# A change to a kernel

A Trainium2 kernel in raw Bass. Each change is traced through the code before it is run; then its result is given, and at the end why.

## The inputs

From the reference program:

~~~python
D_MODEL = 2048
BATCH = 1
SEQ = 1024
DEPTH = 2
DEC_BATCH = 8
DEC_SEQ = 1
PAST_LEN = 8192
PAGE_SIZE = 128
N_A_LAYERS = DEPTH // 2
N_B_LAYERS = DEPTH - N_A_LAYERS
LRU_WIDTH = D_MODEL
LRU_BLOCKS = 8
LRU_BLOCK_W = LRU_WIDTH // LRU_BLOCKS
CONV_W = 4
LRU_C = 8.0
HEAD_DIM = 64
N_Q_HEADS = D_MODEL // HEAD_DIM
N_KV_HEADS = 8
GROUP = N_Q_HEADS // N_KV_HEADS
ATT_WIDTH = N_Q_HEADS * HEAD_DIM
KV_WIDTH = N_KV_HEADS * HEAD_DIM
WINDOW = 128
BLOCK = WINDOW
N_BUCKETS = 32
MAX_DISTANCE = 128
RMS_EPS = 1e-6
NEG_INF = -1e30
kernel_name = "yoco_rglru_swa_sink_decoder_step"
_drawn_inputs = setup_inputs
def setup_inputs(seed: int = 0) -> dict:
    key = jax.random.key(seed)
    ks = jax.random.split(key, 32)
    def nrm(k, shape, scale):
        return jax.random.normal(k, shape, jnp.float32) * scale
    win_rows = min(WINDOW, PAST_LEN)
    u = jax.random.uniform(ks[10], (N_A_LAYERS, LRU_WIDTH), jnp.float32, 0.9, 0.999)
    s = u ** (1.0 / LRU_C)
    a_lambda = jnp.log(s) - jnp.log1p(-s)
    return {
        "x_prompt": nrm(ks[0], (BATCH, SEQ, D_MODEL), 1.0),
        "x_sample": nrm(ks[1], (DEC_BATCH, DEC_SEQ, D_MODEL), 1.0),
        "state_conv": nrm(ks[2], (N_A_LAYERS, DEC_BATCH, CONV_W - 1, LRU_WIDTH), 1.0),
        "state_h": nrm(ks[3], (N_A_LAYERS, DEC_BATCH, LRU_WIDTH), 0.5),
        "cache_k": nrm(ks[4], (DEC_BATCH, win_rows, N_KV_HEADS, HEAD_DIM), 1.0),
        "cache_v": nrm(ks[5], (DEC_BATCH, win_rows, N_KV_HEADS, HEAD_DIM), 1.0),
        "a_norm_pre": 1.0 + nrm(ks[6], (N_A_LAYERS, D_MODEL), 0.05),
        "a_norm_post": 1.0 + nrm(ks[7], (N_A_LAYERS, D_MODEL), 0.05),
        "a_w_in": nrm(ks[8], (N_A_LAYERS, D_MODEL, 2 * LRU_WIDTH), D_MODEL ** -0.5),
        "a_conv_w": nrm(ks[9], (N_A_LAYERS, CONV_W, LRU_WIDTH), CONV_W ** -0.5),
        "a_conv_b": nrm(ks[11], (N_A_LAYERS, LRU_WIDTH), 0.02),
        "a_w_r": nrm(ks[12], (N_A_LAYERS, LRU_BLOCKS, LRU_BLOCK_W, LRU_BLOCK_W), LRU_BLOCK_W ** -0.5),
        "a_b_r": nrm(ks[13], (N_A_LAYERS, LRU_WIDTH), 0.02),
        "a_w_i": nrm(ks[14], (N_A_LAYERS, LRU_BLOCKS, LRU_BLOCK_W, LRU_BLOCK_W), LRU_BLOCK_W ** -0.5),
        "a_b_i": nrm(ks[15], (N_A_LAYERS, LRU_WIDTH), 0.02),
        "a_lambda": a_lambda,
        "a_w_out": nrm(ks[16], (N_A_LAYERS, LRU_WIDTH, D_MODEL), LRU_WIDTH ** -0.5),
        "kv_norm": 1.0 + nrm(ks[17], (D_MODEL,), 0.05),
        "w_kv": nrm(ks[18], (D_MODEL, 2 * KV_WIDTH), D_MODEL ** -0.5),
        "b_norm_pre": 1.0 + nrm(ks[19], (N_B_LAYERS, D_MODEL), 0.05),
        "b_norm_post": 1.0 + nrm(ks[20], (N_B_LAYERS, D_MODEL), 0.05),
        "b_w_qg": nrm(ks[21], (N_B_LAYERS, D_MODEL, 2 * ATT_WIDTH), D_MODEL ** -0.5),
        "b_sinks": nrm(ks[22], (N_B_LAYERS, N_Q_HEADS), 1.0),
        "b_w_out": nrm(ks[23], (N_B_LAYERS, ATT_WIDTH, D_MODEL), ATT_WIDTH ** -0.5),
        "rel_bias_table": nrm(ks[24], (N_BUCKETS, N_Q_HEADS), 0.5),
    }
def setup_inputs(seed=0):
    import zlib
    import numpy as np
    out = dict(_drawn_inputs(seed))
    spreads = {}
    factors = {'a_b_r': 8.0, 'a_b_i': 7.35, 'b_sinks': 7.483}
    for name, (base, spread) in spreads.items():
        noise = np.random.default_rng([zlib.crc32(name.encode()), seed]).standard_normal(out[name].shape)
        drawn = base * np.exp(spread * noise) if base else spread * noise
        out[name] = __import__('jax').numpy.asarray(drawn.astype(out[name].dtype))
    for name, factor in factors.items():
        out[name] = (out[name] * factor).astype(out[name].dtype)
    return out
~~~

## The kernel

This version passes the check below. Parts that the changes do not touch are left out, as marked.

~~~python
from contextlib import ExitStack
import concourse.bass as bass
import concourse.mybir as mybir
import numpy as np
F32 = mybir.dt.float32
F32R = mybir.dt.float32r
ALU = mybir.AluOpType
ACT = mybir.ActivationFunctionType
AXX = mybir.AxisListType.X
P = 128
D = 2048
SEQ = 1024
NB = 8
NT = SEQ + NB
GROUPS = 3
TG = NT // GROUPS
KT = D // P
QK = 4
NQ = KT // QK
BLK = 128
NBLK = SEQ // BLK
# ... lines 22 to 28 left out
EPS = 1e-6
# ... lines 30 to 33 left out
R_GPRE, R_GPOST, R_CW, R_CB, R_BR, R_BI, R_LAM, R_GKV, R_BPRE, R_BPOST, R_SC, R_SH = 0, 1, 2, 6, 7, 8, 9, 10, 11, 12, 13, 37
NROW = R_SH + NB
NOC = 20
# ... lines 37 to 55 left out
def program(nc, t, ctx):
    def sb(name, shape, dt=F32, where=ctx):
        return where.enter_context(nc.sbuf_tensor(name, shape, dt))
# ... lines 59 to 69 left out
    land = xsp[:, :, :, :].bitcast(F32)
    wsp = sb("wsp", [P, NQ, 2, QK, P], F32R)
    raw = sb("raw", [P, NQ, QK, P])
    rstd = sb("rstd", [P, NT])
    prm = sb("prm", [P, KT, NROW])
# ... lines 75 to 78 left out
    ident = sb("ident", [P, P])
    ones = sb("ones", [P, P])
    warm = sb("warm", [P, 3])
# ... lines 82 to 107 left out
    acc = sb("acc", [P, NT], where=z)
    stg = sb("stg", [P, 4, 2, NT], where=z)
    rows = sb("rows", [NOC, D], where=z)
# ... lines 111 to 124 left out
    qz = sb("qz", [P, NB * 72], where=z)
# ... lines 126 to 128 left out
    fin = stg[:, 2:4].rearrange("p a b n -> p (a b n)")
# ... lines 130 to 133 left out
    ps = ctx.enter_context(nc.psum_tensor("ps", [P, 8, 512], F32))
    SETS = (0, 3)
    OC_BANKS = (2, 5, 6, 7)
    FIRST = [(c, kq) for pair in ((0, 1), (2,), (3,)) for c in ((1, 0, 2) if pair == (3,) else (0, 2, 1)) for kq in pair]
    FIRST_BANK = (0, 3, 6)
    FIRST_DONE = [max(n for n, (c, _) in enumerate(FIRST) if c == m) + 1 for m in range(3)]
    X0, X1 = 6, 7
    S = {n: sem(n) for n in (
        "held const_in par_in tab_in x_in0 x_in1 x_in2 x_turned par_turned x_staged x_squared x_hi x_lo xt_out0 xt_out1 "
        "dve_step act_step bias_mm bias_sb bias_out blk_out root_in root_done diag diag_mm rstd_ready tab_ready raw0 "
        "raw1 raw2 raw3 w_gained w_hi w_split w_used psum_read ri_done r_read i_read i_turned cv_ready conv_hi conv_lo "
        "gs_ready gt_ready w_ready root y_ready y_out0 y_out1 o_sq o_out0 o_out1 acc_ready norm_mm land_in0 land_in1 "
# ... lines 146 to 152 stand in the diff
    CREDIT = NQ
    Q_O1 = 16 * A_ITERS
    Q_O1B = Q_O1 + 64
    Q_B = Q_O1B + 64
    Q_O2 = Q_B + 160
    Q_O2B = Q_O2 + 64
    RAW_O1B = [n * A_ITERS + KT for n in (4, 4, 5, 5)]
    RAW_O2B = [n + KT + 10 * B_ITERS + KT for n in RAW_O1B]
    Q_END = Q_O2B + 64
    C_O1, C_B, C_O2 = Q_O1 // NQ, Q_B // NQ, Q_O2 // NQ
# ... lines 163 to 165 left out
    W_O2 = W_B + 160
    W_O2B = W_O2 + 64
    RA, RB = 640, NT - 640
    HALF = RA // 2
    HEAD, TAIL = ((0, HALF), (HALF, HALF)), ((RA, RB),)
    A_COLS = tuple((g * TG, TG) for g in range(GROUPS))
    B_COLS = HEAD + TAIL
# ... lines 173 to 178 stand in the diff
        eng.wait_ge(s, v)
        eng.sem_inc(S["held"], 1)
    def chunk_done(eng, c):
        eng.wait_ge(S["w_used"], c * NQ + NQ + CREDIT)
    class Chain:
        def __init__(self, eng, s, base=0, per=0, i=0):
            self.eng, self.s, self.base, self.per, self.i, self.n = eng, s, base, per, i, 0
        def step(self, op):
            op.then_inc(self.s, 1)
            self.n += 1
        def wait(self):
            self.eng.wait_ge(self.s, self.i * self.per + (self.base + self.n))
        def link(self, op):
            self.step(op)
            self.wait()
# ... lines 194 to 209 left out
    def _(sp):
        sp.dma_start(ident[:], t["ident"]).then_inc(S["const_in"], 16)
# ... lines 212 to 225 left out
        for n in range(9):
            slot = n % 3
# ... lines 228 to 234 left out
            if n < 8:
                sp.dma_start(xr[:, slot, :], t["x_prompt"][0, n * P:(n + 1) * P, :]).then_inc(S[f"x_in{slot}"], 16)
            else:
                sp.dma_start(xr[0:NB, slot, :], xs).then_inc(S[f"x_in{slot}"], 16)
        sp.dma_start(t["sample_conv"][0, :, 0:2, :], t["state_conv"][0, :, 1:3, :]).then_inc(S["state_out"], 16)
        def quarter(slot, src, split_before):
            sp.wait_ge(S["w_split"], split_before + 1 + CREDIT)
            sp.dma_start(raw[:, slot, :, :], src).then_inc(RAW[slot], 16)
# ... lines 243 to 245 left out
        def lands(kq, used, stored, srcs, n=QK):
# ... lines 247 to 249 left out
            for half, src, cols in srcs:
                sp.dma_start(land[:, kq * QK:kq * QK + n, half, 0:cols],
                             src[kq * QK:kq * QK + n, :, 0:cols].rearrange("k p n -> p k n")).then_inc(LAND[kq], 16)
        def a_loads(i, first):
# ... lines 254 to 259 left out
            for slot, w in ((0, w_r), (1, w_i)):
                sp.wait_ge(S["w_split"], b + 2 * NQ + slot + 1 + CREDIT)
                sp.dma_start(raw[:, slot, :, :].rearrange("p a b -> p (a b)").rearrange("p (k c) -> p k c", k=2),
                             w[bass.ds(i, 1)].rearrange("o p k c -> p (o k) c")).then_inc(RAW[slot], 16)
# ... lines 264 to 284 left out
        for kq in range(NQ):
# ... lines 286 to 288 left out
            for half, src in ((1, x_t), (0, o_t)):
                sp.dma_start(land[:, kq * QK:kq * QK + QK, half, RA:NT], src[kq * QK:kq * QK + QK, :, RA:NT].rearrange("k p n -> p k n"))\
                    .then_inc(LAND[kq], 16)
        def group(i, first):
            b = i * 40 + W_B
            for c, (what, j) in enumerate(B_CHUNKS):
                if what == "q":
                    sp.wait_ge(S["b_used"], i * 4 + j + 1)
                    sp.dma_start(bb[:, j % 2, :, :], bias_blk[bass.ds(i * 8 + j * 2, 2)].rearrange("h q k -> q h k"))\
                        .then_inc(S[f"b_in{j % 2}"], 16)
                if c == 5:
                    if not first:
                        sp.wait_ge(S["smp_dve"], i * 3 - 2)
                    for r0, n, j0 in ((1, P - 1, BLK), (0, 1, 2 * BLK - 1)):
                        sp.dma_start(sbias[:, r0:r0 + n], bias_row[bass.ds(i * NB, NB), j0:j0 + n]
                                     .rearrange("(o h) n -> o h n", o=1).to_broadcast([NB, NB, n]), allow_slow_non_contiguous=True).then_inc(S["smp_b_in"], 16)
# ... lines 305 to 323 left out
                chunk(w_ob, i * 256 + m * P, i * 8 + m * NQ + W_O2)
        with sp.Fori(0, O_ITERS) as i:
            for m in range(2):
                chunk(w_ob, i * 256 + m * P, i * 8 + m * NQ + W_O2B)
        for kq in range(NQ):
            sp.wait_ge(S["fin_turned"], kq * QK + QK)
            for m in range(2):
                sp.wait_ge(S[f"o_out{m}"], 16 + 16 * (3 * O_ITERS + kq * 2 + 2))
# ... lines 332 to 341 stand in the diff
    @block.gpsimd
    def _(pool):
        pool.sem_inc(S["w_split"], CREDIT)
        pool.memset(ones[:], 1.0).then_inc(S["ones_ready"], 1)
        def split(slot, loads, free, count, gain, k0, also=None, gained=None):
            hold(pool, RAW[slot], loads * 16)
            hold(pool, S["w_used"], free + 1 + CREDIT)
            if also is not None:
                hold(pool, S["ri_done"], also + 1)
            hi, lo, w = wsp[:, slot, 0], wsp[:, slot, 1], raw[:, slot]
            if gain is None:
                pool.tensor_copy(hi, w).then_inc(S["w_hi"], 1)
                hold(pool, S["w_hi"], count)
                pool.tensor_tensor(lo, w, hi.bitcast(F32), ALU.subtract).then_inc(S["w_split"], 1)
                return
            for k in range(QK):
                op = pool.tensor_scalar(w[:, k], w[:, k], prm[:, k0 + k, gain:gain + 1], 1.0, ALU.mult, ALU.mult)
            op.then_inc(S["w_gained"], 1)
            hold(pool, S["w_gained"], gained)
            for k in range(QK):
                op = pool.tensor_scalar(hi[:, k], w[:, k], 1.0, 1.0, ALU.mult, ALU.mult)
            op.then_inc(S["w_hi"], 1)
            hold(pool, S["w_hi"], count)
            pool.tensor_tensor(lo, w, hi.bitcast(F32), ALU.subtract).then_inc(S["w_split"], 1)
# ... lines 366 to 376 left out
        def out_phase(loads, qb, own):
            with pool.Fori(0, O_ITERS) as i:
                for m in range(2):
                    for j in range(NQ):
                        split(j, i * 2 + m + 1 + loads[j], i * 8 + m * NQ + j - NQ + qb, i * 8 + m * NQ + j + 1 + own, None, 0)
        def low_parts(done):
            with pool.Fori(0, O_ITERS) as i:
                for m in range(2):
                    for j in range(NQ):
                        hold(pool, S["w_hi2"], i * 8 + m * NQ + j + 1 + done)
# ... lines 387 to 391 left out
        loads = [n + 2 * KT for n in loads]
        def group(i, chunks):
            for c in chunks:
                for j in range(NQ):
                    split(j, i * NBC + c + 1 + loads[j], i * 40 + c * NQ + j - NQ + Q_B, i * 40 + c * NQ + j + 1 + W_O1B,
                          R_GKV if c < 2 else R_BPRE, j * QK, gained=i * 40 + c * NQ + j + 1)
        with pool.Fori(0, B_ITERS) as i:
            group(i, range(NBC))
# ... lines 400 to 405 stand in the diff
        pe.sem_inc(S["ri_done"], 1)
        pe.wait_ge(S["const_in"], 16)
        pe.wait_ge(S["par_in"], 16 * 12)
        for k in range(KT):
            op = pe.transpose(ps[:, X0 + k // 8, (k % 8) * NROW:(k % 8 + 1) * NROW], xr[0:NROW, 2, k * P:(k + 1) * P],
                              ident[0:NROW, 0:NROW])
        op.then_inc(S["x_turned"], 1)
        pe.wait_ge(S["par_turned"], 2)
        def turn_x(n):
            w = P if n < 8 else NB
            pe.wait_ge(S[f"x_in{n % 3}"], 16 * (n // 3 + 1))
            for j in range(NQ):
                if n >= 1:
                    pe.wait_ge(S["x_staged"], (n - 1) * NQ + j + 1)
                for k in range(QK):
                    op = pe.transpose(ps[:, 4 + j, k * P:k * P + w],
                                      xr[0:w, n % 3, (j * QK + k) * P:(j * QK + k + 1) * P], ident[0:w, 0:w])
# ... lines 423 to 437 left out
        def token_rms():
            pe.wait_ge(S["ones_ready"], 1)
            for n in range(9):
# ... lines 441 to 443 left out
                pe.matmul(out, ones[0:w, :], dg[0:w, n % 2, 0:w], start=True, stop=True).then_inc(S["diag_mm"], 1)
        def gemm(c, w0, which, ready, parts=None, slots=range(NQ), order=range(NQ),
                 scored=None, cols=A_COLS):
            b0 = SETS[which]
# ... lines 448 to 451 left out
            pe.wait_ge(S["psum_read"], c + 1)
# ... lines 453 to 511 left out
        def first_chunks(c_base, w_base, ready, third_free):
            for n, (c, kq) in enumerate(FIRST):
                if kq == 0 and c < 2:
                    pe.wait_ge(S["psum_read"], c_base + c + 1)
# ... lines 516 to 527 left out
        def out_chunk(c, w0, which, cols):
            b0 = SETS[which]
            pe.wait_ge(S["psum_read"], c + 1)
# ... lines 531 to 539 left out
        def range_sum(count, cols, bank):
            pe.wait_ge(S["acc_ready"], count)
            for g, (at, w) in enumerate(cols):
                op = pe.matmul(ps[:, bank + g, 0:w], ones[:], acc[:, at:at + w], start=True, stop=True)
            op.then_inc(S["norm_mm"], 1)
# ... lines 545 to 550 left out
        pe.wait_ge(S["psum_read"], C_O1 + 5)
# ... lines 552 to 564 left out
        def opening():
# ... lines 566 to 573 left out
            pe.wait_ge(S["psum_read"], C_B + 1)
            pe.wait_ge(S["x1_lo"], KT)
# ... lines 576 to 580 left out
            for j in range(NQ):
# ... lines 582 to 585 left out
                pe.wait_ge(S["x1_lo"], KT + j * QK + QK)
                products(j, (2,)).then_inc(S["w_used"], 1)
        def scores(i, j, b, bank):
            n = i * 32 + j * NBLK + b
            pe.wait_ge(S["s_read"], n + 1)
            if b == 0:
                pe.wait_ge(S["psum_read"], i * NBC + Q_CHUNK[j] + C_B + 3)
# ... lines 593 to 621 left out
        def turn_kv(i):
            pe.wait_ge(S["psum_read"], i * NBC + C_B + 4)
# ... lines 624 to 631 left out
        def sample_turn(i):
            pe.wait_ge(S["o_read"], i * 32 + 33)
            pe.wait_ge(S["pt_lo"], i * 32 + 33)
            pe.wait_ge(S["smp_k_in"], i * 32 + 32)
            for b in range(NB):
                op = pe.transpose(ps[:, X0 + b // 4, (b % 4) * P:(b % 4 + 1) * P], kcv[:, b, :], ident[:])
            op.then_inc(S["smp_pe"], 1)
        def sample_scores(i):
            pe.wait_ge(S["smp_q"], i * 4 + 4)
            pe.wait_ge(S["smp_act"], i * 4 + 2)
            for b in range(NB):
                op = pe.matmul(ps[0:HD, X0, 0:P], qz[:, b * HD:(b + 1) * HD], kst[:, b, :], start=(b == 0), stop=(b == NB - 1))
            op.then_inc(S["smp_pe"], 1)
        def sample_probs(i):
            hold(pe, S["smp_dve"], i * 3 + 2)
            pe.transpose(ps[:, X0, P:P + HD], sp_, ident[0:HD, 0:HD]).then_inc(S["smp_pe"], 1)
        def sample_mix(i):
            pe.wait_ge(S["smp_act"], i * 4 + 4)
            pe.wait_ge(S["smp_v_in"], i * 32 + 32)
            for b in range(NB):
                op = pe.matmul(ps[:, X1, b * NB:(b + 1) * NB], kcv[:, b, :], spT[:, b * NB:(b + 1) * NB], start=True, stop=True)
            op.then_inc(S["smp_pe"], 1)
        def body(i, first):
# ... lines 655 to 664 left out
            for j, c in enumerate(ATT_AT):
                for b in range(NBLK):
                    at(c * 8 + b + 2, lambda j=j, b=b: turn(i, j, b))
            for j, c in enumerate(ATT_AT):
                bank = SETS[(c + 1) % 2]
                for b in range(NBLK):
                    at(c * 8 + b, lambda j=j, b=b, bank=bank: scores(i, j, b, bank))
            for c in range(NBC):
# ... lines 673 to 676 left out
                if c - 1 in ATT_AT:
                    scored = i * 32 + ATT_AT.index(c - 1) * NBLK + NBLK + 1
                if c == 3:
                    pe.wait_ge(S["kv_ready"], i + 1)
                gemm(i * NBC + c + C_B, i * 40 + c * NQ + W_B, c % 2, None, parts[c], scored=scored, cols=B_COLS)
            sample_mix(i)
        body(0, True)
        with pe.Fori(1, B_ITERS) as i:
            body(i, False)
        def final_turn(k, n):
# ... lines 687 to 698 stand in the diff
        first_chunks(C_O2, W_O2, KT, samples_read)
        out_chunk(3 + C_O2, 3 * NQ + W_O2, 1, HEAD)
        with pe.Fori(2, O_ITERS) as i:
            for m in range(2):
                out_chunk(i * 2 + m + C_O2, i * 8 + m * NQ + W_O2, m, HEAD)
        for m in range(KT):
            out_chunk(m + KT + C_O2, m * NQ + W_O2B, m % 2, TAIL)
            if m == 0:
                range_sum(4, HEAD, X0)
# ... lines 708 to 716 stand in the diff
            act.sem_inc(S[f"x1_out{s}"], 16)
        for n in ("o_out0", "o_out1", "y_out0", "y_out1", "yb_out0", "yb_out1", "fin_out0", "fin_out1"):
            act.sem_inc(S[n], 16)
        act.sem_inc(S["kv_out"], 64)
        act.sem_inc(S["pt_ready"], 1)
        act.sem_inc(S["pt_lo"], 1)
        act.sem_inc(S["r_read"], 1)
        act.sem_inc(S["fin_sb"], 2)
        act.wait_ge(S["x_turned"], 1)
        for n in range(2):
            act.activation(prm[:, n * 8:n * 8 + 8, :].rearrange("p a b -> p (a b)"), ps[:, X0 + n, 0:8 * NROW], ACT.Copy)\
                .then_inc(S["par_turned"], 1)
        act.wait_ge(S["root_in"], 1)
        act.activation(spt[:, 1, :], spt[:, 0, :], ACT.Exp, scale=-1.0).then_inc(S["root_done"], 1)
        for n in range(9):
            w = P if n < 8 else NB
# ... lines 733 to 746 left out
        act.dma_start(bias_row[:, :], rstd[0:NH, 0:BW]).then_inc(S["bias_out"], 16)
# ... lines 748 to 751 left out
        act.activation(sxs[:, 1, 0:8], sxs[:, 0, 0:8], ACT.Sqrt).then_inc(S["root_done"], 1)
        act.activation(sxs[0:NB, 1, 8:9], sxs[0:NB, 0, 8:9], ACT.Sqrt).then_inc(S["root_done"], 1)
        def conv_hi(i, g):
            act.activation(csp[:, g % 2, 0, :, :], cv[:, :, grp(g)], ACT.Copy).then_inc(S["conv_hi"], 1)
# ... lines 756 to 760 left out
        def restage(loaded, cols, quarters, tiles=QK):
            for kq in quarters:
                act.wait_ge(LAND[kq], loaded)
                for k in range(kq * QK, kq * QK + tiles):
                    act.activation(xsp[:, k, 0, 0:cols], land[:, k, 1, 0:cols], ACT.Copy).then_inc(S["stage_hi"], 1)
        A_STEPS = 12
        def recurrent(i, last):
# ... lines 768 to 772 left out
            for g in range(GROUPS):
                for m in range(2):
# ... lines 775 to 778 left out
                    act.activation(hm, ps[:, X0, 0:TG], ACT.Tanh, bias=hbr[:, bass.ds(k, 1)], scale=0.5).then_inc(S["r_read"], 1)
# ... lines 780 to 793 left out
            act.activation(h[:, :, :], h[:, :, :], ACT.Sqrt).then_inc(S["root"], 1)
# ... lines 795 to 797 left out
            if last:
# ... lines 799 to 801 left out
                for m in range(2):
                    act.wait_ge(S["y_ready"], i * 2 + m + 1)
                    act.activation(xsp[:, KT - 2 + m, 0, :], (gs[:], g1)[m], ACT.Copy).then_inc(S["stage_hi"], 1)
# ... lines 805 to 811 left out
        def split_hi(loads, q0, m, j):
            act.wait_ge(RAW[j], 16 * (loads[j] + m + 1))
            act.wait_ge(S["w_used"], m * NQ + j - NQ + q0 + 1 + CREDIT)
            act.activation(wsp[:, j, 0], raw[:, j], ACT.Copy).then_inc(S["w_hi2"], 1)
        def out_read(c_base, done, c, cols, first=None):
            slot = c % 2
# ... lines 818 to 823 left out
            act.wait_ge(S[f"o_out{slot}"], (c + done) // 2 * 16 + 16)
            act.wait_ge(S["o_sq"], c + done + 1)
# ... lines 826 to 828 left out
            op.then_inc(S["psum_read"], 1)
            act.wait_ge(S["psum_read"], c + c_base + 3)
            at, w = cols[0][0], sum(w for _, w in cols)
            act.dma_start(o_t[row, :, at:at + w], stg[:, slot, 0, at:at + w]).then_inc(S[f"o_out{slot}"], 16)
        def first_pass(c_base, done, lo):
            with act.Fori(lo, O_ITERS - 1) as i:
                for m in range(2):
# ... lines 836 to 838 left out
                    act.wait_ge(S["o_sq"], c + done + 1)
# ... lines 840 to 842 left out
                    op.then_inc(S["psum_read"], 1)
                    act.wait_ge(S["psum_read"], c + c_base + 3)
                    act.dma_start(o_t[bass.ds(c, 1), :, 0:RA].rearrange("o p n -> (o p) n"), stg[:, m, 0, 0:RA]).then_inc(S[f"o_out{m}"], 16)
        def head_loads(kq, done, x):
            for m in range(2):
                act.wait_ge(S[f"o_out{m}"], 16 + 16 * (done // 2 + kq * 2 + 2))
            for half, src in ((0, o_t), (1, x)):
                act.dma_start(land[:, kq * QK:kq * QK + QK, half, 0:RA], src[kq * QK:kq * QK + QK, :, 0:RA].rearrange("k p n -> p k n"))\
                    .then_inc(LAND[kq], 16)
        def roots(done, places):
            for n, r in enumerate(places):
                act.wait_ge(S["root_in"], done + n + 1)
                act.activation(r, r, ACT.Sqrt).then_inc(S["root_done"], 1)
        def x1_tile(k, n):
# ... lines 857 to 859 left out
            act.activation(xsp[:, k, 0, at:at + w], x1, ACT.Copy).then_inc(S["x1_hi"], 1)
            if n < KT:
                if k >= 2:
                    act.wait_ge(S["x1_acc"], k - 1)
                act.activation(fin[:, (4 + k % 2) * RA:(5 + k % 2) * RA], x1, ACT.Square).then_inc(S["x1_sq"], 1)
            else:
                if k >= 4:
                    act.wait_ge(S["x1_sum"], k - 3)
                act.activation(stg[:, k // 2 % 2, k % 2, 0:w], x1, ACT.Square).then_inc(S["x1_sq"], 1)
# ... lines 869 to 877 left out
        act.dma_start(t["prompt_conv"][0, 0], rows[0:3, :]).then_inc(S["state_out"], 16)
        act.dma_start(t["sample_conv"][0, :, 2, :], rows[3:11, :]).then_inc(S["state_out"], 16)
        act.dma_start(t["prompt_h"][0], rows[11:12, :]).then_inc(S["state_out"], 16)
        act.dma_start(t["sample_h"][0], rows[12:20, :]).then_inc(S["state_out"], 16)
# ... lines 882 to 911 left out
        def keys_values(i):
            act.wait_ge(S["psum_read"], i * NBC + C_B + 3)
# ... lines 914 to 919 left out
            act.activation(kvo[:, 0, :], ps[:, X1, 3 * P:4 * P], ACT.Copy).then_inc(S["v_hi"], 1)
            act.activation(ol[HD:HD + NB, 0:P], ps[0:NB, 3, 0:P], ACT.Copy)
            act.activation(kvo[:, 1, :], ps[:, 3, P:2 * P], ACT.Copy)
            act.activation(ol[HD:HD + NB, P:2 * P], ps[0:NB, 3, 2 * P:3 * P], ACT.Copy).then_inc(S["kv_ready"], 1)
# ... lines 924 to 927 left out
            act.dma_start(sk[:, col], ol[HD:HD + NB, P:2 * P]).then_inc(S["kv_out"], 16)
            act.dma_start(sv[:, col], ol[HD:HD + NB, 0:P]).then_inc(S["kv_out"], 16)
# ... lines 930 to 938 left out
        def turned(i, j, b):
# ... lines 940 to 944 left out
            else:
                act.activation(pt[:, :, :].rearrange("p h c -> p (h c)"), ps[:, X0, :], ACT.Copy).then_inc(S["pt_ready"], 1)
        def output_low(i, j, b):
            act.wait_ge(S["o_done"], i * 32 + j * NBLK + b + 1)
            act.activation(ol[0:HD, :], ps[HD:P, X1, 0:2 * BLK], ACT.Copy).then_inc(S["o_low"], 1)
# ... lines 950 to 957 left out
        def sample_keys(i):
            act.wait_ge(S["s_read"], i * 32 + 33)
            act.dma_start(kcv, ck[:, :, bass.ds(i * P, P)]).then_inc(S["smp_k_in"], 16)
        def sample_new_key(i):
            act.wait_ge(S["smp_k_in"], i * 32 + 16)
            act.wait_ge(S["kv_out"], i * 64 + 128)
            act.dma_start(kcv[0:1, :, :], skn[:, :, bass.ds(i * P, P)]).then_inc(S["smp_k_in"], 16)
        def sample_turned(i):
            act.wait_ge(S["smp_pe"], i * 4 + 1)
            act.dma_start(kcv, cv_[:, :, bass.ds(i * P, P)]).then_inc(S["smp_v_in"], 16)
            for n in range(2):
                act.activation(kst[:, n * 4:n * 4 + 4, :].rearrange("p a b -> p (a b)"), ps[:, X0 + n, :], ACT.Copy)\
                    .then_inc(S["smp_act"], 1)
        def sample_new_value(i):
            act.wait_ge(S["smp_v_in"], i * 32 + 16)
            act.dma_start(kcv[0:1, :, :], svn[:, :, bass.ds(i * P, P)]).then_inc(S["smp_v_in"], 16)
        def sample_exp(i):
            act.wait_ge(S["smp_dve"], i * 3 + 1)
            act.activation(sx[:, 3:4], sx[:, 2:3], ACT.Exp)
            act.activation(sp_, sp_, ACT.Exp, bias=sx[:, 1:2], accum_out=sx[:, 4:5]).then_inc(S["smp_act"], 1)
        def sample_probs(i):
            act.wait_ge(S["smp_pe"], i * 4 + 3)
            act.activation(spT, ps[:, X0, P:P + HD], ACT.Copy).then_inc(S["smp_act"], 1)
        def attention(i, last):
# ... lines 982 to 994 left out
            if last:
                for kq, at in enumerate((79.5, 81, 83)):
# ... lines 997 to 1001 left out
        def last_tiles(i):
            act.wait_ge(S["w_used"], Q_O2 + CREDIT)
            for j in (2, 3):
                act.wait_ge(S["y_ready"], i * 4 + j + 1 + 2 * A_ITERS)
                act.activation(xsp[:, i * 4 + j, 0, 0:SEQ], q[:, j % 2, 0:SEQ], ACT.Copy).then_inc(S["stage_hi"], 1)
        with act.Fori(0, B_ITERS - 1) as i:
            attention(i, False)
        attention(B_ITERS - 1, True)
# ... lines 1010 to 1028 stand in the diff
        first_pass(C_O2, 2 * KT, 2)
        out_read(C_O2, 2 * KT, KT - 2, HEAD)
        act.activation(warm[:, 2:3], ident[:, 0:1], ACT.Sqrt)
        for j in range(NQ):
            split_hi(RAW_O2B, Q_O2B, 0, j)
        out_read(C_O2, 2 * KT, KT - 1, HEAD)
        for n in range(4):
            act.wait_ge(S[f"x1_out{n}"], 144)
        head_loads(0, 2 * KT, x1_t)
        for m in range(KT):
            if m < KT - 1:
                for j in range(NQ):
                    split_hi(RAW_O2B, Q_O2B, m + 1, j)
            out_read(C_O2, 2 * KT, m + KT, TAIL)
            if m == 0:
                roots(8, [rstd[:, at:at + w] for at, w in HEAD])
            if m in LOAD_AT:
                head_loads(LOAD_AT[m], 2 * KT, x1_t)
# ... lines 1047 to 1056 stand in the diff
        for n, v in (("psum_read", 2), ("o_sq", 2), ("s_read", 1),
                     ("o_read", 1), ("i_read", 1)):
            dve.sem_inc(S[n], v)
        dve.wait_ge(S["tab_in"], 112)
        own.step(dve.memset(tab[NBUCKET:NBUCKET + 1, :], 1.0))
        own.link(dve.tensor_scalar(nsks[:], nsks[:], -1.0, None, ALU.mult))
        dve.tensor_scalar(nsk[:], nsk[:], -1.0, None, ALU.mult).then_inc(S["tab_ready"], 1)
        dve.wait_ge(S["par_turned"], 2)
        lam = prm[:, :, R_LAM]
        own.link(dve.tensor_scalar(spt[:, 2, :], lam, -1.0, None, ALU.mult))
        dve.tensor_tensor(spt[:, 0, :], lam, spt[:, 2, :], ALU.max).then_inc(S["root_in"], 1)
        own.step(dve.tensor_scalar(hbr[:], prm[:, :, R_BR], 0.5, None, ALU.mult))
        own.step(dve.tensor_scalar(hbi[:], prm[:, :, R_BI], 0.5, None, ALU.mult))
        own.link(dve.tensor_scalar(spt[:, 2, :], spt[:, 2, :], 0.0, 2.0, ALU.max, ALU.mult))
        dve.wait_ge(S["root_done"], 1)
        e_, s_, s2_ = spt[:, 1, :], spt[:, 0, :], spt[:, 3, :]
        own.link(dve.tensor_scalar(s_, e_, 2.0, None, ALU.add))
        own.link(dve.reciprocal(s_, s_))
        own.link(dve.tensor_tensor(s_, s_, e_, ALU.mult))
        own.link(dve.tensor_tensor(s2_, s_, s_, ALU.mult))
        own.link(dve.tensor_scalar(sp2[:], s2_, 1.0 / 17.0, 1.0 / 15.0, ALU.mult, ALU.add))
# ... lines 1078 to 1080 left out
        own.link(dve.scalar_tensor_tensor(out=sp2[:], in0=sp2[:], scalar=4.0, in1=s_, op0=ALU.mult, op1=ALU.mult))
# ... lines 1082 to 1096 left out
        dve.tensor_copy(rstd[0:NH, 0:BW], ps[0:NH, 3, 0:BW]).then_inc(S["bias_sb"], 1)
        def mean_eps(out, in_):
            return dve.tensor_scalar(out, in_, 1.0 / D, EPS, ALU.mult, ALU.add)
        own.step(mean_eps(sxs[:, 0, 0:8], sxs[:, 0, 0:8]))
        mean_eps(sxs[0:NB, 0, 8:9], sxs[0:NB, 0, 8:9]).then_inc(S["root_in"], 1)
        dve.wait_ge(S["root_done"], 3)
        own.step(dve.reciprocal(sxs[:, 1, 0:8], sxs[:, 1, 0:8]))
        own.link(dve.reciprocal(sxs[0:NB, 1, 8:9], sxs[0:NB, 1, 8:9]))
        for n in range(9):
            w = P if n < 8 else NB
            if n >= 2:
                dve.wait_ge(S["diag_mm"], n - 1)
            dve.tensor_scalar(dg[0:w, n % 2, 0:w], ident[0:w, 0:w], sxs[0:w, 1, n:n + 1], None, ALU.mult).then_inc(S["diag"], 1)
        dve.wait_ge(S["diag_mm"], 9)
        dve.wait_ge(S["bias_out"], 16)
        own.step(dve.tensor_copy(rstd[:, 0:512], ps[:, 6, :]))
        own.step(dve.tensor_copy(rstd[:, 512:SEQ], ps[:, 7, :]))
        dve.tensor_copy(rstd[:, SEQ:NT], ps[:, 0, 3 * P:3 * P + NB]).then_inc(S["rstd_ready"], 1)
# ... lines 1115 to 1120 stand in the diff
            for g, (at, w) in enumerate(cols):
                src = ps[:, SETS[which] + g, 0:w]
                if scale is None:
                    op = dve.tensor_tensor(dst[:, at:at + w], src, rstd[:, at:at + w], ALU.mult)
                else:
                    op = dve.scalar_tensor_tensor(out=dst[:, at:at + w], in0=src, scalar=scale, in1=rstd[:, at:at + w],
                                                  op0=ALU.mult, op1=ALU.mult)
                if last is None:
# ... lines 1129 to 1131 left out
        def silu(n, dst, which, cols=A_COLS):
            for g, (at, w) in enumerate(cols):
                dve.wait_ge(S["gt_ready"], n * GROUPS + g + 1)
                op = dve.scalar_tensor_tensor(out=dst[:, at:at + w], in0=ps[:, SETS[which] + g, 0:w], scalar=1.0,
                                              in1=dst[:, at:at + w], op0=ALU.add, op1=ALU.mult)
            op.then_inc(S["psum_read"], 1)
        A_STEPS = 22
        base = own.end()
        def restage(before, cols, quarters, tiles=QK):
            for n, kq in enumerate(quarters):
# ... lines 1142 to 1145 left out
        def recurrent(i, last):
            own = Chain(dve, S["dve_step"], base, A_STEPS, i)
            for m in range(2):
# ... lines 1149 to 1154 left out
                dve.wait_ge(S["psum_read"], c + 3)
# ... lines 1156 to 1178 left out
            for g in range(GROUPS):
                for m in range(2):
# ... lines 1181 to 1183 left out
                    dve.scalar_tensor_tensor(out=cv[:, m, grp(g)], in0=ps[:, X1, 0:TG], scalar=1.0, in1=cv[:, m, grp(g)],
                                             op0=ALU.add, op1=ALU.mult).then_inc(S["i_read"], 1)
# ... lines 1186 to 1199 left out
            for m in range(2):
# ... lines 1201 to 1208 left out
                dve.wait_ge(S["psum_read"], i * 4 + 6)
# ... lines 1210 to 1224 left out
        def add_squares(c_base, done, c, slot, cols):
            at, w = cols[0][0], sum(w for _, w in cols)
            dve.wait_ge(S["psum_read"], c + c_base + 3)
            dve.wait_ge(S["o_sq"], c + done + 2)
            dve.tensor_tensor(acc[:, at:at + w], acc[:, at:at + w], stg[:, slot, 1, at:at + w], ALU.add).then_inc(S["o_sq"], 1)
        def first_pass(c_base, done):
# ... lines 1231 to 1233 left out
            dve.wait_ge(S["o_sq"], done + KT + 2)
            dve.sem_inc(S["acc_ready"], 1)
        def inverse_root(summed, done, places):
            dve.wait_ge(*summed)
            for out, sums in places:
                mean_eps(out, sums).then_inc(S["root_in"], 1)
            for n, (out, _) in enumerate(places):
                dve.wait_ge(S["root_done"], 1 + done + n + 1)
                op = dve.reciprocal(out, out)
            return op
        own = Chain(dve, S["dve_step"], base)
# ... lines 1245 to 1251 left out
        def x1_tile(k, n):
# ... lines 1253 to 1255 left out
            dve.wait_ge(LAND[k // QK], 48 if n < KT else 80)
# ... lines 1257 to 1259 left out
            if n < KT:
                own.link(dve.tensor_tensor(ps[:, 1:3, 0:HALF], halves(o), ps[:, X0:X0 + 2, 0:HALF], ALU.mult))
                dve.scalar_tensor_tensor(out=halves(x1), in0=ps[:, 1:3, 0:HALF], scalar=prm[:, k, R_GPOST:R_GPOST + 1], in1=halves(x),
                                         op0=ALU.mult, op1=ALU.add).then_inc(S["x1_ready"], 1)
            else:
                own.link(dve.tensor_tensor(ps[:, 4, 0:w], o, ps[:, 3, 0:w], ALU.mult))
                dve.scalar_tensor_tensor(out=x1, in0=ps[:, 4, 0:w], scalar=prm[:, k, R_GPOST:R_GPOST + 1], in1=x,
                                         op0=ALU.mult, op1=ALU.add).then_inc(S["x1_ready"], 1)
        def x1_low(k, n):
            at, w = (0, RA) if n < KT else (RA, RB)
            x1 = fin[:, (k % 4) * RA:(k % 4) * RA + w]
            dve.wait_ge(S["x1_hi"], n + 1)
            dve.tensor_tensor(xsp[:, k, 1, at:at + w], x1, xsp[:, k, 0, at:at + w].bitcast(F32), ALU.subtract).then_inc(S["x1_lo"], 1)
# ... lines 1273 to 1278 left out
            else:
                dve.wait_ge(S["x1_acc"], k)
                op = dve.tensor_tensor(total if k < KT - 1 else halves(acc[:, 0:RA]), sq, total, ALU.add)
            op.then_inc(S["x1_acc"], 1)
        for m in range(KT):
# ... lines 1284 to 1288 left out
            if m == KT - 2:
                inverse_root((S["norm_mm"], 2), 4, [(rstd[:, at:at + w], ps[:, X0 + g, 0:w]) for g, (at, w) in enumerate(HEAD)])\
                    .then_inc(S["rstd_ready"], 1)
# ... lines 1292 to 1296 left out
            if m == X1_AT[KT - 1] - 1:
                x1_low(KT - 1, KT - 1)
                dve.wait_ge(S["x1_acc"], KT)
                dve.sem_inc(S["acc_ready"], 1)
        dve.wait_ge(S["o_sq"], 2 * KT + 2)
        dve.sem_inc(S["acc_ready"], 1)
# ... lines 1303 to 1308 left out
        inverse_root((S["x1_sum"], KT), 7, [(rstd[:, RA:NT], ps[:, X1, 0:RB])]).then_inc(S["rstd_ready"], 1)
        dve.wait_ge(S["rstd_ready"], 3)
        for s in range(4):
            dve.wait_ge(S[f"x1_out{s}"], 144)
        dve.sem_inc(S["b_used"], 2)
        def softmax_in(i, j, b, own):
# ... lines 1315 to 1328 left out
            if b == NBLK - 1:
                dve.sem_inc(S["b_used"], 1)
# ... lines 1331 to 1347 left out
        def probs_lo(i, j, b):
            dve.wait_ge(S["pt_ready"], i * 32 + j * NBLK + b + 2)
            lo = BLK if b == 0 else 0
            dve.tensor_tensor(ptl[:, :, lo:2 * BLK], ps[:, X0, :].rearrange("p (h c) -> p h c", h=2)[:, :, lo:2 * BLK],
                              pt[:, :, lo:2 * BLK].bitcast(F32), ALU.subtract).then_inc(S["pt_lo"], 1)
# ... lines 1353 to 1359 left out
        def chunk_out(i, c):
# ... lines 1361 to 1366 left out
            elif what == "q":
                dve.wait_ge(S[f"yb_out{j % 2}"], i * 32 + 16 * (j // 2) + 16)
                evac(cc, q[:, j % 2, :], c % 2, scale=0.125, last=S["psum_read"], cols=B_COLS)
                dve.wait_ge(S["psum_read"], cc + 3)
# ... lines 1371 to 1374 left out
                op.then_inc(S["smp_q"], 1)
            else:
                evac(cc, gb, c % 2, cols=B_COLS)
        def gate_out(i, c, step, own):
# ... lines 1379 to 1381 left out
            else:
                dve.wait_ge(S["psum_read"], i * NBC + c + C_B + 3)
                own.step(dve.tensor_copy(gsm[:, bass.ds(i * 4 + j, 1), :].rearrange("p o n -> p (o n)"), gb[:, SEQ:NT]))
                dve.wait_ge(S["o_read"], i * 32 + j * NBLK + NBLK + 1)
# ... lines 1386 to 1388 left out
        def sample_max(i, own):
# ... lines 1390 to 1395 left out
            dve.tensor_tensor(sx[:, 2:3], sx[:, 1:2], sk, ALU.subtract).then_inc(S["smp_dve"], 1)
        def sample_scale(i, own):
            dve.wait_ge(S["smp_act"], i * 4 + 3)
            own.link(dve.tensor_tensor(sx[:, 5:6], sx[:, 3:4], sx[:, 4:5], ALU.add))
            own.link(dve.reciprocal(sx[:, 5:6], sx[:, 5:6]))
            dve.tensor_scalar(sp_, sp_, sx[:, 5:6], None, ALU.mult).then_inc(S["smp_dve"], 1)
        def sample_out(i):
            dve.wait_ge(S["smp_pe"], i * 4 + 4)
# ... lines 1404 to 1407 left out
            op.then_inc(S["smp_dve"], 1)
# ... lines 1409 to 1433 left out
        def sample_gate(tiles, own):
            own.wait()
            dve.wait_ge(S["smp_dve"], 3 * (tiles.stop // 4))
            own.link(dve.scalar_tensor_tensor(out=qs[:, tiles, 0, :], in0=qs[:, tiles, 0, :], scalar=0.5, in1=gsm[:, tiles, :],
                                              op0=ALU.mult, op1=ALU.mult))
        def y_stage(kq, own):
# ... lines 1440 to 1442 left out
            own.step(dve.tensor_tensor(xsp[:, k4, 1, SEQ:NT], qs[:, k4, 0, :], xsp[:, k4, 0, SEQ:NT].bitcast(F32), ALU.subtract))
            for n in range(QK):
                k = kq * QK + n
                y = land[:, k, 1, 0:SEQ] if k < KT - 2 else q[:, k % 2, 0:SEQ]
# ... lines 1447 to 1453 left out
        own = Chain(dve, S["dve_step"], base + B_STEPS * (B_ITERS - 1))
        attention(B_ITERS - 1, own, True)
        clear_acc()
        def final(k, n, at, w, landed):
            slot = fin[:, (k % 6) * RA:(k % 6) * RA + w]
            dve.wait_ge(LAND[k // QK], landed)
            if n >= 6:
                dve.wait_ge(S["fin_turned"], n - 5)
            own.link(dve.tensor_tensor(slot, land[:, k, 0, 0:w], rstd[:, at:at + w], ALU.mult))
            dve.scalar_tensor_tensor(out=slot, in0=slot, scalar=prm[:, k, R_BPOST:R_BPOST + 1], in1=land[:, k, 1, 0:w],
# ... lines 1464 to 1470 stand in the diff
                dve.wait_ge(S["rstd_ready"], 4)
# ... lines 1472 to 1483 stand in the diff
def kernel(**inputs):
    import concourse.bacc as bacc
    from concourse.bass_utils import run_bass_kernel_spmd
    nc = bacc.Bacc("TRN2", target_bir_lowering=False, num_devices=1)
    arrays, t = {}, {}
    for name, a in {**inputs, "ident": np.eye(P, dtype=np.float32), "onehot": bucket_one_hot()}.items():
        a = np.ascontiguousarray(a)
# ... lines 1491 to 1496 left out
    return tuple(r.results[0][f"out_{name}"] for name, _ in _OUTS)
~~~

## The check

Each version is built for the chip and then run in the instruction-level simulator with its race detector on. The run must end, and the outputs must be finite and agree with the reference within bounds. A version can fail by a data race, a semaphore race, a deadlock, NaN or inf, wrong values, a read of memory that it has not written, or a refusal by the build. The simulator fills memory that was never written with NaN and refuses most reads of bytes that still belong to an earlier tile.

## Change 1, to the kernel above

~~~diff
--- before.py
+++ after.py
@@ -146,7 +146,7 @@
         "land_in2 land_in3 stage_hi stage_used x1_ready x1_scaled x1_back x1_sum x1_sq x1_out0 x1_out1 x1_out2 x1_out3 "
         "oc_ready oc_turned oc_sb state_out s_done s_read negm p_exp p_ready p_turned pt_ready o_done o_read b_in0 "
         "b_in1 v_turned v_hi v_lo kv_ready pt_lo o_low kv_out yb_out0 yb_out1 fin_ready fin_turned fin_sb fin_out0 "
-        "fin_out1 ys_out smp_k_in smp_v_in smp_b_in smp_q smp_pe smp_act smp_dve ones_ready b_used w_hi2 x1_hi x1_lo x1_acc").split()}
+        "fin_out1 ys_out fin_out2 fin_out3 fin_og fin_pt fin_pool fin_smp rstd_ps smp_k_in smp_v_in smp_b_in smp_q smp_pe smp_act smp_dve ones_ready b_used w_hi2 x1_hi x1_lo x1_acc").split()}
     LAND = [S[f"land_in{i}"] for i in range(NQ)]
     RAW = [S[f"raw{i}"] for i in range(NQ)]
     G1_SLOTS = (2, 3, 2, 3)
@@ -173,6 +173,14 @@
     X1_AT = [3 + n * 11 // KT for n in range(KT)]
     FIN_AT = [3 + n * 12 // KT for n in range(KT)]
     LOAD_AT = {-1: 0, 1: 1, 3: 2, 5: 3}
+    POOL_TILES = tuple(range(2, KT, 3))
+    DVE_TILES = tuple(k for k in range(KT) if k not in POOL_TILES)
+    END_BANK = (1, 4, 0, 3)
+    def end_slot(k):
+        n = len(POOL_TILES) + DVE_TILES.index(k) % 5 if k in DVE_TILES else POOL_TILES.index(k)
+        return fin[:, n * RB:(n + 1) * RB]
+    def end_out(k):
+        return stg[:, k % 2, k // 2 % 2, 0:(NBLK - RA // BLK) * BLK]
     def grp(g):
         return slice(g * TG, (g + 1) * TG)
     def hold(eng, s, v):
@@ -332,10 +340,16 @@
             for half, src in ((1, x1_t), (0, o_t)):
                 sp.dma_start(land[:, kq * QK:kq * QK + QK, half, 0:RB], src[kq * QK:kq * QK + QK, :, RA:NT].rearrange("k p n -> p k n"))\
                     .then_inc(LAND[kq], 16)
+        yp = t["y_prompt"][0].rearrange("(b p) (k c) -> k p b c", p=P, c=P)
+        for k in range(KT):
+            sp.wait_ge(S["fin_sb"], 2 + KT + k + 1)
+            sp.dma_start(yp[k, :, RA // BLK:NBLK, :], end_out(k).rearrange("p (b c) -> p b c", c=P)).then_inc(S[f"fin_out{k % 4}"], 16)
+        sp.wait_ge(S["fin_smp"], KT // 4)
+        sp.dma_start(t["y_sample"].rearrange("b o n -> (b o) n"), rows[0:NB, :]).then_inc(S["ys_out"], 16)
         sp.wait_ge(S["state_out"], 16 * 5)
         sp.wait_ge(S["kv_out"], 64 * B_ITERS + 64)
-        sp.wait_ge(S["fin_out0"], 16 * 17)
-        sp.wait_ge(S["fin_out1"], 16 * 17)
+        for n in range(4):
+            sp.wait_ge(S[f"fin_out{n}"], 16 * 13 if n < 2 else 16 * 4)
         sp.wait_ge(S["ys_out"], 16)
         for s in range(4):
             sp.wait_ge(S[f"x1_out{s}"], 144)
@@ -400,6 +414,21 @@
         loads = [n + NBC * B_ITERS for n in loads]
         out_phase(loads, Q_O2, W_O2 - 64)
         low_parts(64)
+        def gained(k):
+            pool.wait_ge(LAND[k // QK], 160)
+            pool.tensor_scalar(end_slot(k), land[:, k, 0, 0:RB], prm[:, k, R_BPOST:R_BPOST + 1], 1.0, ALU.mult, ALU.mult)\
+                .then_inc(S["fin_og"], 1)
+        pool.wait_ge(S["fin_turned"], KT)
+        for k in POOL_TILES[:-1]:
+            gained(k)
+        pool.wait_ge(S["rstd_ready"], 5)
+        for n, k in enumerate(POOL_TILES):
+            if n == len(POOL_TILES) - 2:
+                gained(POOL_TILES[-1])
+            pool.wait_ge(S["fin_og"], len(POOL_TILES) - (n < len(POOL_TILES) - 2))
+            pool.tensor_tensor(end_slot(k), end_slot(k), rstd[:, RA:NT], ALU.mult).then_inc(S["fin_pt"], 1)
+            pool.wait_ge(S["fin_pt"], n + 1)
+            pool.tensor_tensor(end_slot(k), end_slot(k), land[:, k, 1, 0:RB], ALU.add).then_inc(S["fin_pool"], 1)
     @block.tensor
     def _(pe):
         pe.sem_inc(S["w_used"], CREDIT)
@@ -687,12 +716,22 @@
             b0, slot = SETS[n % 2] + 1, fin[:, (k % 6) * RA:(k % 6 + 1) * RA]
             pe.wait_ge(S["fin_ready"], n + 1)
             pe.wait_ge(S["fin_sb"], n + 1)
-            blocks = RA // BLK if n < KT else NBLK - RA // BLK
-            for b in range(blocks):
+            for b in range(RA // BLK):
                 op = pe.transpose(ps[:, b0 + b // 4, (b % 4) * P:(b % 4 + 1) * P], slot[:, b * BLK:(b + 1) * BLK], ident[:])
-            if n >= KT:
-                op = pe.transpose(ps[0:NB, b0 + 1, 0:P], slot[:, RB - NB:RB], ident[:])
             op.then_inc(S["fin_turned"], 1)
+        def end_turn(k):
+            if k in DVE_TILES:
+                pe.wait_ge(S["fin_ready"], KT + DVE_TILES.index(k) + 1)
+            else:
+                pe.wait_ge(S["fin_pool"], POOL_TILES.index(k) + 1)
+            pe.wait_ge(S["fin_sb"], KT + max(k - 1, 2))
+            if k >= 8 and k % 4 == 0:
+                pe.wait_ge(S["fin_smp"], k // 4 - 1)
+            slot = end_slot(k)
+            for b in range(NBLK - RA // BLK):
+                pe.transpose(ps[:, END_BANK[k % 4], b * P:(b + 1) * P], slot[:, b * BLK:(b + 1) * BLK], ident[:])
+            pe.transpose(ps[0:NB, (2, 5)[k // 4 % 2], k % 4 * P:(k % 4 + 1) * P], slot[:, RB - NB:RB], ident[:])\
+                .then_inc(S["fin_turned"], 1)
         def samples_read():
             pe.wait_ge(S["smp_act"], 4 * B_ITERS)
             pe.wait_ge(S["smp_dve"], 3 * B_ITERS)
@@ -708,9 +747,12 @@
             for k in range(KT):
                 if FIN_AT[k] == m:
                     final_turn(k, k)
-        range_sum(5, TAIL, X0)
+        pe.wait_ge(S["acc_ready"], 5)
+        pe.matmul(ps[:, X0, 0:RB], ones[:], acc[:, RA:NT], start=True, stop=False)
+        pe.wait_ge(S["psum_read"], 2 * KT + C_O2 + 2)
+        pe.matmul(ps[:, X0, 0:RB], ones[:], stg[:, 1, 1, RA:NT], start=False, stop=True).then_inc(S["norm_mm"], 1)
         for k in range(KT):
-            final_turn(k, k + KT)
+            end_turn(k)
     @block.scalar
     def _(act):
         for s in range(4):
@@ -1010,19 +1052,22 @@
         yp = t["y_prompt"][0].rearrange("(b p) (k c) -> k p b c", p=P, c=P)
         def final_out(k, n):
             b0, s = SETS[n % 2] + 1, n % 2
-            b_lo, b_hi = (0, RA // BLK) if n < KT else (RA // BLK, NBLK)
-            w = (b_hi - b_lo) * BLK
-            yn = stg[:, s, 0, 0:w]
+            yn = stg[:, s, 0, 0:RA]
             act.wait_ge(S["fin_turned"], n + 1)
             act.wait_ge(S[f"fin_out{s}"], 16 * (n // 2) + 16)
-            act.activation(yn[:, 0:min(w, 512)], ps[:, b0, 0:min(w, 512)], ACT.Copy)
-            if n < KT:
-                op = act.activation(yn[:, 512:w], ps[:, b0 + 1, 0:w - 512], ACT.Copy)
-            else:
-                op = act.activation(rows[0:NB, k * P:(k + 1) * P], ps[0:NB, b0 + 1, 0:P], ACT.Copy)
-            op.then_inc(S["fin_sb"], 1)
+            act.activation(yn[:, 0:512], ps[:, b0, 0:512], ACT.Copy)
+            act.activation(yn[:, 512:RA], ps[:, b0 + 1, 0:RA - 512], ACT.Copy).then_inc(S["fin_sb"], 1)
             act.wait_ge(S["fin_sb"], n + 3)
-            act.dma_start(yp[k, :, b_lo:b_hi, :], yn.rearrange("p (b c) -> p b c", c=P)).then_inc(S[f"fin_out{s}"], 16)
+            act.dma_start(yp[k, :, 0:RA // BLK, :], yn.rearrange("p (b c) -> p b c", c=P)).then_inc(S[f"fin_out{s}"], 16)
+        def end_read(k):
+            act.wait_ge(S["fin_turned"], KT + k + 1)
+            if k % 4 < 2:
+                act.wait_ge(S[f"fin_out{k % 4}"], 16 * (9 + k // 4))
+            elif k >= 4:
+                act.wait_ge(S[f"fin_out{k % 4}"], 16 * (k // 4))
+            act.activation(end_out(k), ps[:, END_BANK[k % 4], 0:(NBLK - RA // BLK) * BLK], ACT.Copy).then_inc(S["fin_sb"], 1)
+            if k % 4 == 3:
+                act.activation(rows[0:NB, (k - 3) * P:(k + 1) * P], ps[0:NB, (2, 5)[k // 4 % 2], :], ACT.Copy).then_inc(S["fin_smp"], 1)
         for n, c in enumerate((1, 0, 2)):
             out_read(C_O2, 2 * KT, n, HEAD, first=c)
         out_read(C_O2, 2 * KT, 3, HEAD)
@@ -1047,10 +1092,12 @@
             for k in range(KT):
                 if FIN_AT[k] == m:
                     final_out(k, k)
-        roots(10, [rstd[:, RA:NT]])
+        act.wait_ge(S["norm_mm"], 5)
+        act.activation(ps[:, X0, 0:RB], ps[:, X0, 0:RB], ACT.Sqrt, bias=warm[:, 1:2], scale=1.0 / D).then_inc(S["root_done"], 1)
+        act.wait_ge(S["rstd_ready"], 5)
+        act.activation(ps[:, X0, 0:RB], rstd[:, RA:NT], ACT.Copy).then_inc(S["rstd_ps"], 1)
         for k in range(KT):
-            final_out(k, k + KT)
-        act.dma_start(t["y_sample"].rearrange("b o n -> (b o) n"), rows[0:NB, :]).then_inc(S["ys_out"], 16)
+            end_read(k)
     @block.vector
     def _(dve):
         own = Chain(dve, S["dve_step"])
@@ -1115,6 +1162,7 @@
         dve.wait_ge(S["rstd_ready"], 1)
         dve.wait_ge(S["xt_out0"], 16 * 5)
         dve.wait_ge(S["xt_out1"], 16 * 4)
+        own.step(dve.memset(warm[:, 1:2], EPS))
         own.link(dve.memset(u[:, 0:4], 0.0))
         def evac(c, dst, which, scale=None, last=None, cols=A_COLS):
             chunk_done(dve, c)
@@ -1464,7 +1512,8 @@
                                      op0=ALU.mult, op1=ALU.add).then_inc(S["fin_ready"], 1)
         first_pass(C_O2, 2 * KT)
         for m in range(KT):
-            add_squares(C_O2, 2 * KT, m + KT, m % 2, TAIL)
+            if m < KT - 1:
+                add_squares(C_O2, 2 * KT, m + KT, m % 2, TAIL)
             if m == 0:
                 inverse_root((S["norm_mm"], 4), 8, [(rstd[:, at:at + w], ps[:, X0 + g, 0:w]) for g, (at, w) in enumerate(HEAD)])\
                     .then_inc(S["rstd_ready"], 1)
@@ -1472,12 +1521,23 @@
             for k in range(KT):
                 if FIN_AT[k] == m + 1:
                     final(k, k, 0, RA, 128)
-        dve.wait_ge(S["o_sq"], 4 * KT + 2)
-        dve.sem_inc(S["acc_ready"], 1)
-        inverse_root((S["norm_mm"], 5), 10, [(rstd[:, RA:NT], ps[:, X0, 0:RB])]).then_inc(S["rstd_ready"], 1)
+            if m == KT - 2:
+                dve.wait_ge(S["o_sq"], 4 * KT + 1)
+                dve.sem_inc(S["acc_ready"], 1)
+        dve.wait_ge(S["root_done"], 12)
+        dve.reciprocal(rstd[:, RA:NT], ps[:, X0, 0:RB]).then_inc(S["rstd_ready"], 1)
         dve.wait_ge(S["rstd_ready"], 5)
-        for k in range(KT):
-            final(k, k + KT, RA, RB, 160)
+        for d, k in enumerate(DVE_TILES):
+            slot, w = end_slot(k), ps[:, X1, 0:RB]
+            dve.wait_ge(LAND[k // QK], 160)
+            dve.wait_ge(S["fin_ready"], KT + d)
+            if d == 1:
+                dve.wait_ge(S["rstd_ps"], 1)
+            if d >= 5:
+                dve.wait_ge(S["fin_turned"], KT + DVE_TILES[d - 5] + 1)
+            own.link(dve.scalar_tensor_tensor(out=w, in0=land[:, k, 0, 0:RB], scalar=prm[:, k, R_BPOST:R_BPOST + 1], in1=ps[:, X0, 0:RB] if d else rstd[:, RA:NT],
+                                              op0=ALU.mult, op1=ALU.mult))
+            dve.tensor_tensor(slot, land[:, k, 1, 0:RB], w, ALU.add).then_inc(S["fin_ready"], 1)
 _OUTS = [("y_prompt", (1, SEQ, D)), ("y_sample", (NB, 1, D)), ("prompt_conv", (1, 1, 3, D)), ("prompt_h", (1, 1, D)),
          ("prompt_k", (1, BLK, NKV, HD)), ("prompt_v", (1, BLK, NKV, HD)), ("sample_conv", (1, NB, 3, D)),
          ("sample_h", (1, NB, D)), ("sample_k", (NB, 1, NKV, HD)), ("sample_v", (NB, 1, NKV, HD))]
~~~

### Trace

1. Hunks in order.
- H1: new semaphores fin_out2, fin_out3, fin_og, fin_pt, fin_pool, fin_smp, rstd_ps.
- H2: POOL_TILES = (2,5,8,11,14), DVE_TILES the other 11, END_BANK (1,4,0,3), `end_slot` in `fin`, `end_out` in `stg[:, 0:2]`.
- H3: SP stores the tail of y_prompt and y_sample; new closing waits.
- H4: Pool computes five tail tiles in `fin`.
- H5: `final_turn` head only; `end_turn` uses banks 1,4,0,3 and 2,5.
- H6: the tail sum becomes two matmuls into bank 6, reading `acc` and `stg[:, 1, 1]`.
- H7: `final_out` head only; `end_read` writes `end_out` and `rows`.
- H8: ACT Sqrt in place in bank 6, then a copy of `rstd` into bank 6.
- H9: memset of `warm[:, 1:2]`.
- H10: the last `add_squares` is dropped, acc_ready moves earlier, and DVE tail tiles go through bank 7.

2. Shapes. NT = 1032, RA = 640, RB = 392. `fin` holds 2·2·1032 = 4128 columns. Ten end slots need 3920, which fits. `end_out` is 384 wide and matches 3 blocks. The sample transposes fill `ps[0:8, 2 or 5, 0:512]`. Pool operands are all SBUF. Each DVE op has at most one PSUM input: bank 6 in the first op, `w` in the second.

3. Counts. FIN_AT runs 3,3,4,5,6,6,7,8,9,9,10,11,12,12,13,14, so all head tiles are issued by m = 14.
- fin_out0/1: credit 16 plus 8 head stores gives 144, plus 4 tail stores gives 208 = 16·13. fin_out2/3 reach 64. The closing waits match.
- `end_read`: k=0 waits 144, k=4 waits 160, k=12 waits 192. k=6 waits fin_out2 ≥ 16 and k=15 waits fin_out3 ≥ 48. Each is the previous store of the same buffer.
- fin_sb is 18 after the head. SP waits 19+k, met by `end_read(k)`.
- `end_turn(k)` waits 16+max(k−1,2): 18 for k ≤ 3, 19 for k=4, 30 for k=15. In general that is `end_read(k−4)`, the previous reader of the same bank.
- fin_smp: k=8 waits 1, k=12 waits 2, SP waits 4.
- o_sq: credit 2 plus 63 adds gives 65 = `4 * KT + 1`. ACT's last `out_read` waits 31+32+1 = 64, which is reachable.
- root_done: the removed `inverse_root(…, 10, …)` waited 1+10+1 = 12, the same as the new wait. norm_mm still reaches 5.

4. Pool chain. fin_og is 4 after four `gained`. n=0..2 wait 5−1 = 4; n=3 issues `gained(14)` and waits 5. Does `gained` overwrite head slots still being read? `pool.wait_ge(S["fin_turned"], KT)` precedes it, so it does not. `rstd[:, RA:NT]` is read after rstd_ready ≥ 5, and the add waits fin_pt. No fault in this chain.

5. H6. Does the second matmul read the squares before they exist? It waits psum_read ≥ 32+C_O2+2. The credit is 2, so that count belongs to `out_read` of chunk C_O2+31, slot 1. The lines of `out_read` that write `stg[:, slot, 1]` are left out; `add_squares` used the same count for this read. Between start and stop no other matmul is issued to bank 6. The first matmul waits acc_ready 5, which follows DVE's m=0 read of banks 6 and 7. The total equals the former sum.

6. H8 and H9. `warm[:, 1:2]` is written and completed by the following `own.link`, long before ACT's Sqrt. One other use of `warm` is left out. Sqrt(sum/D + EPS) follows norm_mm 5, the reciprocal follows root_done 12, and the copy back follows rstd_ready 5. DVE reads bank 6 from d=1, after rstd_ps. At d=0 it touches only bank 7 while ACT writes bank 6, so no bank is shared.

7. DVE tail. `w` is reused after `fin_ready ≥ KT + d`. Slots: d=0 → columns 1960–2352, d=1 → 2352–2744, d=2 → 2744–3136, d=3 → 3136–3528, d=4 → 3528–3920. For d ≥ 5 the wait is on the turn of tile d−5. For d < 5 the removed `final` wait on fin_turned n−5 has no replacement. The head slots are k%6·640, so tile 15 sits at 1920–2560 and overlaps d=0. Is PE's read of tile 15 finished? `final_turn(15)` comes at m=14, before the norm matmuls. The Trainium skill, "PSUM — Partial Sum Buffer", states that matmuls start and complete in program order. So norm_mm 5 → root_done 12 → DVE orders it.

8. Banks of `end_turn(0..3)`. The head readers of banks 1,2,4,5 are covered by fin_sb ≥ 18. Banks 0 and 3, read by `out_read`, are covered by the psum_read wait in step 5.

9. `end_out(k)` against earlier users.
- k%4 = 0,1 give `stg[:, 0/1, 0, 0:384]`. The head y stores are awaited through fin_out. The tail o_t stores read columns 640–1032, which are disjoint.
- k%4 = 2,3 give `stg[:, 0/1, 1, 0:384]`, the head squares, last read by DVE before acc_ready 4. PE's H6 read is columns 640 upward, also disjoint.

10. Neighbours on ACT in `end_read`: a collision on banks 2 and 5? PE writes bank 2 for k=0..3, bank 5 for 4..7, bank 2 for 8..11. ACT reads bank 2 at k=3, after fin_turned 20. PE returns to bank 2 only at k=8, after fin_smp 1. ACT reads bank 5 at k=7, and PE returns at k=12 after fin_smp 2. First use of bank 5 at k=4 follows fin_sb 19. These are ordered.

11. Deadlock search. Pool waits LAND 160, and SP issues those loads before its new store loop, gated on fin_turned ≤ 16 and o_out. The last o_out store is issued by ACT before its norm_mm wait. DVE d=5 (k=7) waits the turn of k=0; d=10 (k=15) waits the turn of k=7. PE turn 7 needs fin_ready 22 (d=5) and `end_read(3)`. `end_read(4)` needs SP's store 0, which needs fin_sb 19. All waits point backwards.

12. Removed waits. The last `add_squares` carried DVE's psum_read wait; DVE now reaches it through root_done 12. Does a threshold become ambiguous? fin_out{s} stores are serialised by the `end_read` waits. SP's first fin_out0 increment follows ACT's wait for 144 by way of fin_sb 19. ACT's copy into bank 6 follows its own Sqrt through root_done and rstd_ready. DVE's rewrite of `rstd[:, RA:NT]` is far after its attention-phase reads, through `own.link` waits. The semaphore total stays under the 256 on the core, of which some are reserved; whether the builder allows seven more, the Trainium skill does not say.

13. Weighing. No printed line gives a race, a cycle or a wrong count. The riskiest new access is DVE's write of `end_slot(0)` over head tile 15's columns without a fin_turned wait. It is closed by `dve.wait_ge(S["root_done"], 12)`, which follows the norm matmul issued after `final_turn(15)`. The residual risks are the omitted `out_read` lines and the semaphore count. The forecast is a pass.

Verdict before the run: it passes the check (chance of passing: 66 in 100).

### Result

The version passed the check. It also gave the right result on a Trainium2 chip.

## Why change 1 passed

A near version failed with a data race:

~~~text
PsumBankConflict: PSUM bank conflict (core 0): DVE READ(ps) and the earlier Activation READ(ps) both use PSUM bank 6, partitions 0-31, and nothing orders them: the earlier instruction is Activation instruction #1729 and engine DVE is only synchronized with Activation instructions through #1728.
Prior Instruction I-14516 : ACT Activation wait:S[rstd_ready]>=5 out=[dt.float32@rstd_set+640:[[1032, 128], [1, 392]]] in=[dt.float32@ps_set+3072:[[4096, 128], [1, 392]], 0, 1, 0] func=ActivationFunctionType.Copy  update:S[rstd_sb]++1
[cut]
~~~

From that version to this one (the hunks that bear on the fault; 2 others are left out):

~~~diff
--- before.py
+++ after.py
@@ -1096,5 +1096,5 @@
         act.activation(ps[:, X0, 0:RB], ps[:, X0, 0:RB], ACT.Sqrt, bias=warm[:, 1:2], scale=1.0 / D).then_inc(S["root_done"], 1)
         act.wait_ge(S["rstd_ready"], 5)
-        act.activation(rstd[:, RA:NT], ps[:, X0, 0:RB], ACT.Copy).then_inc(S["rstd_sb"], 1)
+        act.activation(ps[:, X0, 0:RB], rstd[:, RA:NT], ACT.Copy).then_inc(S["rstd_ps"], 1)
         for k in range(KT):
             end_read(k)
@@ -1526,5 +1526,5 @@
                 dve.sem_inc(S["acc_ready"], 1)
         dve.wait_ge(S["root_done"], 12)
-        dve.reciprocal(ps[:, X0, 0:RB], ps[:, X0, 0:RB]).then_inc(S["rstd_ready"], 1)
+        dve.reciprocal(rstd[:, RA:NT], ps[:, X0, 0:RB]).then_inc(S["rstd_ready"], 1)
         dve.wait_ge(S["rstd_ready"], 5)
         for d, k in enumerate(DVE_TILES):
@@ -1532,7 +1532,9 @@
             dve.wait_ge(LAND[k // QK], 160)
             dve.wait_ge(S["fin_ready"], KT + d)
+            if d == 1:
+                dve.wait_ge(S["rstd_ps"], 1)
             if d >= 5:
                 dve.wait_ge(S["fin_turned"], KT + DVE_TILES[d - 5] + 1)
-            own.link(dve.scalar_tensor_tensor(out=w, in0=land[:, k, 0, 0:RB], scalar=prm[:, k, R_BPOST:R_BPOST + 1], in1=ps[:, X0, 0:RB],
+            own.link(dve.scalar_tensor_tensor(out=w, in0=land[:, k, 0, 0:RB], scalar=prm[:, k, R_BPOST:R_BPOST + 1], in1=ps[:, X0, 0:RB] if d else rstd[:, RA:NT],
                                               op0=ALU.mult, op1=ALU.mult))
             dve.tensor_tensor(slot, land[:, k, 1, 0:RB], w, ALU.add).then_inc(S["fin_ready"], 1)
~~~

The place most exposed is PSUM bank 6 (X0) once rstd_ready reaches 5: ACT and DVE are both released by that one count. In this version DVE's reciprocal writes `rstd[:, RA:NT]` in SBUF, ACT copies it back into `ps[:, X0, 0:RB]`, tile d = 0 takes `rstd[:, RA:NT]` and touches only bank 7, and `if d == 1: dve.wait_ge(S["rstd_ps"], 1)` holds every later DVE read of bank 6 until ACT's write has completed.

In the near version the reciprocal stayed in bank 6. ACT's copy out of it (I-14516, `wait:S[rstd_ready]>=5`, offset 3072 = 6·512) and DVE's reads of it both followed rstd_ready 5, and the printed hunks show no DVE wait on `rstd_sb` before those reads. The message gives exactly that pair, a DVE read and an Activation read of bank 6 with nothing ordering them; the DVE instruction is cut off, likely the d = 0 `scalar_tensor_tensor`.

The rule comes from the message and from the Trainium skill, "PSUM — Partial Sum Buffer": two engines on one bank and quadrant at once collide, a read against a read included, with an error status and wrong data. The two agree. The near version on a chip: not run.

The trace in hindsight. Step 6 decided it: after the reciprocal, DVE reads bank 6 only from d = 1 after rstd_ps, and d = 0 touches only bank 7. Step 3 says of the `end_turn` wait "In general that is `end_read(k−4)`"; this holds for k ≥ 4 only, since for k ≤ 3 the count 18 is the last head `final_out`. The other counts recompute as given. Steps 5, 6 and 9 rested on left-out lines: the writer of `stg[:, slot, 1]`, another use of `warm`, and the head `add_squares` loop. The pass settles those doubts and the seven added semaphores, and the chip run gave the right result.

To carry over. When one semaphore count releases two engines onto a value held in PSUM, check that they never use the same bank and quadrant unordered, even when both only read; a wait by one of them on the other's completion, or an SBUF copy to read instead, cures it.
